# Adding a series of small marker loads on the sync queue, with their own SBUF buffer and semaphore

A Trainium2 kernel in Tile, reviewed for correctness before it was run.

## The reference

~~~python
import numpy as np
def setup_inputs():
    batch, n_heads, seq, head_dim = 8, 12, 1024, 64
    return {
        "attn_weights": np.random.randn(batch, n_heads, seq, seq).astype(np.float32),
        "v": np.random.randn(batch, n_heads, seq, head_dim).astype(np.float32),
    }
def reference(attn_weights: np.ndarray, v: np.ndarray) -> np.ndarray:
    return np.einsum('bhqs,bhsd->bhqd', attn_weights, v).astype(np.float32)
import numpy as _np_drawn
_drawn = setup_inputs
def setup_inputs():
    _np_drawn.random.seed(5946337)
    return _drawn()
~~~

## The kernel before

This version passed the check below.

~~~python
from contextlib import ExitStack
import concourse.bass as bass
import concourse.tile as tile
from concourse import bass_utils, mybir
from concourse.bass import ds, ts
from concourse._compat import with_exitstack
@with_exitstack
def kernel_body(
    ctx: ExitStack,
    tc: tile.TileContext,
    attn_weights: bass.AP,
    v: bass.AP,
    out: bass.AP,
):
    nc = tc.nc
    fp32 = mybir.dt.float32
    bf16 = mybir.dt.bfloat16
    PE, DVE, ACT = (getattr(mybir.EngineType, x) for x in ("PE", "DVE", "Activation"))
    B, H, Q, S = attn_weights.shape
    D = v.shape[-1]
    NH = B * H
    P = 128
    VH = 4
    VP = P // VH
    G = Q // VP // 2
    GH = G // 2
    HP = P // 2
    KW = S // (2 * P)
    SB = S // P
    V8 = 2 * VH
    VB = S // (P // V8) // SB
    VR = 32
    NV = NH // VH
    NU = 2 * NV
    HELD_FROM = NV - 8
    BY_SYNC = NV - 4
    NO = 8 + 2
    V_SLOT = 4
    V_AT_ONCE = 4
    V_LOADS = {2: 2, **{q: V_AT_ONCE for q in range(V_AT_ONCE, NV, V_AT_ONCE)}}
    HALVED = NU - 2
    TOGETHER = 8
    BURSTS = {8: ((0, 8),), 16: ((8, 2), (10, 6))}
    ENDS = [2 * q + 2 for q in BURSTS] + [HALVED]
    WHOLE = [n - m for m, n in zip([0] + ENDS, ENDS)]
    def slot(q):
        return q % NO
    attn_q = attn_weights.rearrange("b (hq four) (p r) s -> (b hq) (four p) (r s)", four=VH, p=VP)
    out_q = out.rearrange("b (hq four) (p r) d -> (b hq) (four p) (r d)", four=VH, p=VP)
    out_h = out.rearrange("b h q d -> (b h) q d")
    def out_n(q, fours):
        return out_h[ds(q * VH, fours * VH)].rearrange(
            "(n four) (p r) d -> (four p) n (r d)", four=VH, p=VP
        )
    v_h = v.rearrange("b h q d -> (b h) q d")
    def v_n(q, fours):
        return v_h[ds(q * VH, fours * VH)].rearrange(
            "(n eight) (p r) d -> (eight p) n (r d)", eight=V8, p=P // V8
        )
    def on_dve(g):
        return g % 8 in (0, 2, 4, 5, 7)
    def count_of(g):
        return sum(on_dve(x) == on_dve(g) for x in range(g + 1))
    PER_DVE = sum(on_dve(g) for g in range(G))
    PER_ACT = G - PER_DVE
    sem = tc.alloc_semaphore
    sb = lambda name, shape, dt: nc.alloc_sbuf_tensor(name, shape, dt).ap()
    ident = sb("ident", [P, P], fp32)
    spread = sb("spread", [P, V8, P + VB - 1], bf16)
    abf = [sb(f"abf{i}", [P, G, S], bf16) for i in range(2)]
    at = sb("at", [P, G, KW, P, 2], bf16)
    vr = sb("vr", [P, V_AT_ONCE // 2, VB, SB * D], bf16)
    vbf = sb("vbf", [P, SB, VH, D], bf16)
    ot = sb("ot", [P, GH, P], fp32)
    osb = sb("osb", [P, NO, 2 * G, D], fp32)
    v32 = osb[:, V_SLOT].rearrange("p r d -> p (r d)")
    v_first = v_n(0, 2)[:, 0].rearrange("p (half x) -> p half x", half=2)
    vr_first = vr[:, 0].rearrange("p (half b) x -> p half (b x)", half=2)
    bank = [nc.alloc_psum_tensor(f"bank{i}", [P, 512], fp32).ap() for i in range(8)]
    pt = [b.rearrange("p (k j) -> p k j", k=KW) for b in bank[:4]]
    po = bank[4:6]
    px = bank[6:8]
    s_abf = [sem(f"s_abf{i}") for i in range(2)]
    s_second = {n: sem(f"s_second{n}") for n in range(HALVED, NU)}
    s_v0, s_v, s_cast = sem("s_v0"), sem("s_v"), sem("s_cast")
    s_osb = sem("s_osb")
    s_held, s_end = sem("s_held"), sem("s_end")
    s_t = {True: sem("s_t_dve"), False: sem("s_t_act")}
    s_sp, s_m = sem("s_sp"), sem("s_m")
    s_back = sem("s_back")
    s_cp = [sem(f"s_cp{g}") for g in range(G - 4)]
    s_last, s_ot, s_vbf = sem("s_last"), sem("s_ot"), sem("s_vbf")
    s_out, s_fin = sem("s_out"), sem("s_fin")
    s_const, s_vr = sem("s_const"), sem("s_vr")
    s_half, s_free = sem("s_half"), sem("s_free")
    nc.sync.dma_start(out=v32, in_=v_first[:, 0])
    with tc.tile_critical(sync_engine=mybir.EngineType.Pool, no_gpsimd_drain=True):
        pe = nc.tensor
        def transpose_g(a, g, n):
            if g >= 4:
                pe.wait_ge(s_cp[g - 4], n)
            words = a[:, g].bitcast(fp32).rearrange("p (c k) -> p k c", k=KW)
            for k in range(KW):
                last = pe.matmul(
                    out=pt[g % 4][:, k],
                    lhsT=words[:, k],
                    rhs=ident,
                    is_transpose=True,
                    start=(k == 0),
                    stop=(k == KW - 1),
                )
            last.then_inc(s_t[on_dve(g)])
        def spread_v(n, banks):
            for pair in ((0, 2), (1, 3)):
                for b in range(VB):
                    for h in pair:
                        j = n % 2 * VH + h
                        rows = ds(j * (P // V8) // VR * VR, VR)
                        last = pe.matmul(
                            out=banks[h],
                            lhsT=spread[rows, j, ds(VB - 1 - b, P)],
                            rhs=vr[rows, n // 2, b],
                            start=(b == 0),
                            stop=(b == VB - 1),
                        )
                        if b == VB - 1:
                            last.then_inc(s_sp)
        def transpose_back(parts=((0, 4, px[0]), (4, 4, px[1]))):
            for j0, jn, ps in parts:
                for j in range(jn):
                    last = pe.matmul(
                        out=ps[:, ds(j * P, P)],
                        lhsT=ot[:, j0 + j],
                        rhs=ident,
                        is_transpose=True,
                        start=(j == 0),
                        stop=(j == jn - 1),
                    )
                last.then_inc(s_back)
        def multiply(outs, h, half):
            n = 0
            for kw in range(KW):
                for par in range(2):
                    last = pe.matmul(
                        out=outs,
                        lhsT=vbf[:, 2 * kw + par, h],
                        rhs=at[:, ds(half * GH, GH), kw, ds(h * VP, VP), par],
                        start=(n == 0),
                        stop=(n == SB - 1),
                    )
                    n += 1
            return last
        def pe_unit(i, n, both, loaded, it):
            pe.wait_ge(*loaded)
            for g in range(G):
                if g == GH:
                    pe.wait_ge(s_half, n)
                transpose_g(abf[i], g, n)
            pe.wait_ge(s_ot, both)
            if i == 0:
                pe.wait_ge(s_vr, it)
                which = pe.snap((it - 1) % V_AT_ONCE)
                with pe.If(which > 1):
                    with pe.If(which > 2):
                        spread_v(3, po + px)
                    with pe.Else():
                        spread_v(2, po + px)
                with pe.Else():
                    with pe.If(which > 0):
                        spread_v(1, po + px)
                    with pe.Else():
                        spread_v(0, po + px)
                pe.wait_ge(s_vbf, it * 4)
            transpose_back()
            pe.wait_ge(s_last, both)
            for hp in range(2):
                for h in range(2):
                    for half in range(2):
                        outs = po[hp][ds(half * D, D), ds(h * GH * VP, GH * VP)]
                        last = multiply(outs, 2 * hp + h, half)
                last.then_inc(s_m)
        pe.wait_ge(s_const, 4)
        with nc.Fori(1, NV + 1, 1, engines=(PE,)) as it:
            loaded = pe.snap(it * 16)
            second = pe.snap(it * 2)
            first = pe.snap(second - 1)
            both = pe.snap(it * 4)
            pe_unit(0, first, pe.snap(both - 2), (s_abf[0], loaded), it)
            pe_unit(1, second, both, (s_abf[1], loaded), it)
        pe.wait_ge(s_ot, 2 * (NU + 1))
        transpose_back()
        def engine(dve):
            eng = nc.vector if dve else nc.scalar
            copy = nc.vector.tensor_copy if dve else nc.scalar.copy
            per = PER_DVE if dve else PER_ACT
            e = 0 if dve else 1
            def spread_copy(h, ps, count):
                eng.wait_ge(s_sp, count)
                copy(
                    out=vbf[:, :, h], in_=ps.rearrange("p (k d) -> p k d", k=SB)
                ).then_inc(s_vbf)
            def back_copy(rows, j0, jn, ps, count):
                eng.wait_ge(s_back, count)
                return copy(
                    out=rows.rearrange("p (half j) d -> p j half d", half=2)[:, ds(j0, jn)],
                    in_=ps[:, ds(0, jn * P)].rearrange("p (j half d) -> p j half d", half=2, d=D),
                )
            def rows_of(n):
                return osb[:, slot(n // 2), ds(n % 2 * G, G)]
            def back_copies(rows, count, free=None):
                if free is not None:
                    eng.wait_ge(s_free, free)
                for k in range(2):
                    last = back_copy(rows, 4 * k, 4, px[k], count + k + 1)
                last.then_inc(s_out)
            def copy_g(g, count):
                eng.wait_ge(s_t[dve], count)
                ins = copy(
                    out=at[:, g].rearrange("c k j two -> c (k j two)"),
                    in_=bank[g % 4].bitcast(bf16),
                )
                if g < G - 4:
                    ins.then_inc(s_cp[g])
                elif g == (G - 1 if dve else G - 2):
                    ins.then_inc(s_last)
            def product(count):
                eng.wait_ge(s_m, count)
                copy(
                    out=ot.rearrange("c j (h p) -> c h j p", h=VH)[:, ds(2 * e, 2)],
                    in_=po[e].rearrange("c (h j p) -> c h j p", h=2, j=GH),
                ).then_inc(s_ot)
            mine = [g for g in range(G) if on_dve(g) == dve]
            def unit(n, base, rows, free):
                of_t, of_sp, of_back, of_m = base
                for g in mine:
                    copy_g(g, of_t + (n * per + count_of(g)))
                if n % 2 == 0:
                    spread_copy(e, po[e], of_sp + (2 * n + 2 * e + 2))
                    spread_copy(2 + e, px[e], of_sp + (2 * n + 2 * e + 2))
                if not dve:
                    back_copies(rows, of_back + 2 * n, free)
                product(of_m + (2 * n + e + 1))
            un = 4
            with nc.Fori(1, NU // un + 1, 1, engines=(DVE if dve else ACT,)) as it:
                base = [eng.snap(it * (un * k) - un * k) for k in (per, 2, 2, 2)]
                if dve:
                    for n in range(un):
                        unit(n, base, None, None)
                else:
                    first = eng.snap((it * 2 - 2) % NO)
                    second = eng.snap((it * 2 - 1) % NO)
                    before = eng.snap((it * 2 + (NO - 3)) % NO)
                    free = eng.snap(it + 0)
                    for n, q in enumerate((before, first, first, second)):
                        rows = osb[:, ds(q, 1), ds((n - 1) % 2 * G, G)].rearrange(
                            "p one r d -> p (one r) d"
                        )
                        unit(n, base, rows, free if n == 1 else None)
            k = 1 - e
            back_copy(rows_of(NU - 1), 4 * k, 4, px[k], 2 * NU + k + 1).then_inc(s_fin)
        nc.vector.memset(ident, 0.0).then_inc(s_const)
        nc.vector.memset(spread, 0.0).then_inc(s_const)
        for h in range(2):
            nc.vector.memset(ot[:, :, ds(h * HP, HP)], 0.0).then_inc(s_ot)
        for half in range(2):
            part = ds(half * (SB * D * VB // 4), SB * D * VB // 4)
            last = nc.vector.tensor_copy(out=vr_first[:, 0, part], in_=v32[:, part])
        last.then_inc(s_cast)
        engine(True)
        engine(False)
        nc.scalar.wait_ge(s_held, 16 * (BY_SYNC - HELD_FROM) // 2)
        pool = nc.gpsimd
        def load_attn(n):
            pieces = [(0, G)] if n < HALVED else [(0, GH), (GH, GH)]
            for g0, gn in pieces:
                pool.dma_start(
                    out=abf[n % 2][:, ds(g0, gn)].rearrange("p g s -> p (g s)"),
                    in_=attn_q[n // 2][:, ds((n % 2 * G + g0) * S, gn * S)],
                ).then_inc(s_abf[n % 2] if g0 == 0 else s_second[n], 16)
        def load_v(q, fours):
            pool.dma_start(
                out=vr[:, ds(q % V_AT_ONCE // 2, fours // 2)].rearrange("p n b x -> p n (b x)"),
                in_=v_n(q, fours),
            ).then_inc(s_v, 16)
        def store(q, fours, eng, done):
            eng.wait_ge(s_out, 2 * (q + fours) + 1)
            at_slot = osb[:, ds(slot(q), fours)].rearrange("p n r d -> p n (r d)")
            eng.dma_start(
                out=out_n(q, fours), in_=at_slot,
                **({"single_packet": True} if eng is pool and fours == 2 else {}),
            ).then_inc(done, 16)
        def store_2(q):
            store(q, 2, pool, s_held)
        load_attn(0)
        pool.dma_start(out=vr_first[:, 1], in_=v_first[:, 1]).then_inc(s_v0, 16)
        load_attn(1)
        tc.wait_critical_data_deps()
        pool.wait_ge(s_const, 2)
        pool.affine_select(
            out=ident,
            in_=ident,
            compare_op=mybir.AluOpType.not_equal,
            fill=1.0,
            base=0,
            pattern=[[-1, P]],
            channel_multiplier=1,
        ).then_inc(s_const)
        pool.wait_ge(s_const, 3)
        pool.affine_select(
            out=spread,
            in_=spread,
            compare_op=mybir.AluOpType.not_equal,
            fill=1.0,
            base=VB - 1,
            pattern=[[-P, V8], [-1, P + VB - 1]],
            channel_multiplier=VB,
        ).then_inc(s_const)
        for n in range(NU - 2):
            q, i = n // 2, n % 2
            if i == 0 and q + 1 in V_LOADS:
                pool.wait_ge(s_sp, 4 * (q + 1))
                load_v(q + 1, V_LOADS[q + 1])
            pool.wait_ge(s_t[True], (n + 1) * PER_DVE)
            load_attn(n + 2)
            if i == 0 and q % TOGETHER == 0 and 0 < q <= HELD_FROM:
                for q0, fours in BURSTS[q]:
                    store(q0, fours, pool, s_osb)
        for q in range(HELD_FROM, BY_SYNC, 2):
            store_2(q)
        pool.drain()
        nc.sync.sem_inc(s_free, NO // 2)
        nc.sync.sem_inc(s_half, WHOLE[0])
        nc.sync.wait_ge(s_cast, 1)
        nc.sync.wait_ge(s_v0, 16)
        nc.sync.sem_inc(s_vr, 2)
        for k in range(1, NV // 2):
            stored = 2 * (k - 1)
            if stored in BURSTS:
                done = list(BURSTS).index(stored)
                nc.sync.wait_ge(s_osb, 16 * sum(len(BURSTS[x]) for x in BURSTS if x <= stored))
                nc.sync.sem_inc(s_free, TOGETHER // 2)
                nc.sync.sem_inc(s_half, WHOLE[done + 1])
            if 2 * k in V_LOADS:
                nc.sync.wait_ge(s_v, 16 * (1 + list(V_LOADS).index(2 * k)))
                nc.sync.sem_inc(s_vr, V_LOADS[2 * k])
        for n in range(HALVED, NU):
            nc.sync.wait_ge(s_second[n], 16)
            nc.sync.sem_inc(s_half)
        nc.sync.wait_ge(s_osb, 16 * sum(len(x) for x in BURSTS.values()))
        store(NV - 4, 2, nc.sync, s_end)
        store(NV - 2, 1, nc.sync, s_end)
        nc.sync.wait_ge(s_fin, 2)
        nc.sync.wait_ge(s_out, NU)
        nc.sync.dma_start(
            out=out_q[NV - 1], in_=osb[:, slot(NV - 1)].rearrange("p r d -> p (r d)")
        ).then_inc(s_end, 16)
        landed = nc.scalar.alloc_register("landed")
        nc.scalar.reg_mov(landed, 16 * 3)
    tc.keep_in_program_order(nc.scalar.wait_ge(s_end, nc.scalar.snap(landed)))
    tc.keep_in_program_order(nc.scalar.sem_inc(s_end, 1))
_INS = ['attn_weights', 'v']
_OUTS = [((8, 12, 1024, 64), 'float32')]
def kernel(**inputs):
    import numpy as _np
    import concourse.bacc as _bacc
    import concourse.tile as _tile
    from concourse import mybir as _mybir
    from concourse.bass_utils import run_bass_kernel_spmd as _run
    nc = _bacc.Bacc("TRN2", target_bir_lowering=False, num_devices=1)
    arrays, args = {}, []
    for name in _INS:
        a = _np.ascontiguousarray(inputs[name])
        if a.dtype.kind in "iu":
            a = a.astype(_np.int64)
        arrays[f"in_{name}_dram"] = a
        args.append(nc.dram_tensor(f"in_{name}_dram", a.shape, _mybir.dt.from_np(a.dtype), kind="ExternalInput").ap())
    for i, (shape, dtype) in enumerate(_OUTS):
        dt = _mybir.dt.from_np(_np.dtype(dtype))
        args.append(nc.dram_tensor(f"out_{i}_dram", shape, dt, kind="ExternalOutput").ap())
    with _tile.TileContext(nc) as tc:
        kernel_body(tc, *args)
    r = _run(nc, [arrays], core_ids=[0])
    got = tuple(r.results[0][f"out_{i}_dram"] for i in range(len(_OUTS)))
    return got[0]
~~~

## The change

The change makes the moment when the first output burst has landed visible in a DMA trace. Once that burst is confirmed, the sync engine issues fifteen short loads of `v` rows into a scratch buffer, with 1 to 15 partitions and a distinct row length each, so that every load can be told apart. They count on a new semaphore that is collected before the final stores. The attention product and its outputs are meant to stay as they were.

~~~diff
--- before.py
+++ after.py
@@ -91,9 +91,11 @@
     s_cp = [sem(f"s_cp{g}") for g in range(G - 4)]
     s_last, s_ot, s_vbf = sem("s_last"), sem("s_ot"), sem("s_vbf")
     s_out, s_fin = sem("s_out"), sem("s_fin")
     s_const, s_vr = sem("s_const"), sem("s_vr")
-    s_half, s_free = sem("s_half"), sem("s_free")
+    s_half, s_free, s_mark = sem("s_half"), sem("s_free"), sem("s_mark")
+    mark = sb("mark", [16, 128], fp32)
+    v_rows = v.rearrange("b h q d -> (b h) (q d)")
     nc.sync.dma_start(out=v32, in_=v_first[:, 0])
     with tc.tile_critical(sync_engine=mybir.EngineType.Pool, no_gpsimd_drain=True):
         pe = nc.tensor
         def transpose_g(a, g, n):
@@ -339,15 +341,22 @@
                 done = list(BURSTS).index(stored)
                 nc.sync.wait_ge(s_osb, 16 * sum(len(BURSTS[x]) for x in BURSTS if x <= stored))
                 nc.sync.sem_inc(s_free, TOGETHER // 2)
                 nc.sync.sem_inc(s_half, WHOLE[done + 1])
+                if done == 0:
+                    for k in range(1, 16):
+                        words = 67 if k == 1 else 70 + k
+                        nc.sync.dma_start(
+                            out=mark[:k, :words], in_=v_rows[:k, :words]
+                        ).then_inc(s_mark, 16)
             if 2 * k in V_LOADS:
                 nc.sync.wait_ge(s_v, 16 * (1 + list(V_LOADS).index(2 * k)))
                 nc.sync.sem_inc(s_vr, V_LOADS[2 * k])
         for n in range(HALVED, NU):
             nc.sync.wait_ge(s_second[n], 16)
             nc.sync.sem_inc(s_half)
         nc.sync.wait_ge(s_osb, 16 * sum(len(x) for x in BURSTS.values()))
+        nc.sync.wait_ge(s_mark, 16 * 15)
         store(NV - 4, 2, nc.sync, s_end)
         store(NV - 2, 1, nc.sync, s_end)
         nc.sync.wait_ge(s_fin, 2)
         nc.sync.wait_ge(s_out, NU)
~~~

## The check

The check is the build for the chip, then a run in the instruction-level simulator with its race detector on. The run must end, and the outputs must be finite and agree with the reference within bounds. The ways it can end:

A. it passes
B. a data race: two accesses to the same memory (SBUF, PSUM or DRAM) that nothing orders, a PSUM bank conflict among them
C. a semaphore race: a wait that different increments can meet, or an increment or clear that is not ordered with a wait and can change what the wait sees
D. deadlock or hang: instructions wait on each other for ever, whether the build finds the cycle, the simulator stops, or the run times out
E. NaN or inf turns up in an output or on the way
F. wrong values: finite, but they differ from the reference by more than the check allows
G. a read of memory that was never written or still holds another tile's data, or an access out of bounds
H. the build refuses the kernel: no space, an operand or instruction that the hardware rules do not allow, or a check of the builder such as low-precision accumulation
I. the chip stops the program with an error

## The review, before the run

**Sizes.** NH = 96, so NV = 24 and NU = 48, and G = 16. `BURSTS` has keys 8 and 16. `V_LOADS` has keys 2, 4, 8, 12, 16 and 20.

**The reused loop name.** The inner `for k in range(1, 16)` overwrites the outer `k`. `done == 0` holds only at stored = 8, which is outer k = 5. Afterwards k is 15, and `if 2 * k in V_LOADS` tests 30 where it used to test 10. Neither is a key, so no `s_vr` increment is lost or added. The outer `for` then sets k to 6. The second burst (k = 9, `done` = 1) skips the block. The reuse is harmless with these shapes.

**Semaphore counts.** Fifteen DMAs add 16 each, which gives 240, and `nc.sync.wait_ge(s_mark, 16 * 15)` asks for 240. Only the full set of increments meets it, so sharing one semaphore is sound for this wait. There is no intermediate wait on `s_mark`.

**Deadlock.** The loads wait for nothing beyond the `s_osb` wait that was already there. They are issued after the `s_free` and `s_half` increments, so the engines are released first. No other engine waits on `s_mark`, and the final sync stores only start a little later. No cycle appears.

**Space.** Bytes per partition:
- ident 512, spread 2160
- abf 65536, at 32768
- vr 16384, vbf 4096
- ot 4096, osb 81920

The total is 207472. `mark` adds 512, giving 207984, below the roughly 208 KiB (212992 bytes) that the Trainium skill's SBUF page gives as usable. One more semaphore on about 36 is no problem.

**Shapes and bounds.** `v_rows` is [96, 65536]. The largest slice is [15, 85], inside `mark` [16, 128]. Both sides are fp32 with equal shapes, so no cast is asked of the sync queue.

**Uninitialised reads and numerics.** Nothing reads `mark`, so its unwritten part does no harm. `v` is only read. The path from `abf` through PSUM to `osb` is unchanged, as are its bank and slot waits.

**Ordering of writes to `mark`.** This is the place that deserves the least trust. Every load targets `out=mark[:k, :words]`, always from partition 0, column 0:
- k = 1 writes row 0, words 0 to 66.
- k = 2 writes rows 0 and 1, words 0 to 71.
- k = 3 writes rows 0 to 2, words 0 to 72, and so on up to k = 15.

Each load therefore rewrites bytes of all the earlier ones. Between two loads there is only `.then_inc(s_mark, 16)`, and sync does not wait before issuing the next. The wait for 240 comes after all fifteen have been issued. It orders the group against later sync instructions, but not the members against each other.

The shared sync queue does not supply the missing order. The Trainium skill's page "DMA: Bandwidth & Descriptors" says that two DMAs through one engine and queue are not ordered in their writes, and that the completion semaphore is the ordering available. It also says that the partition count sets how many SDMA engines a load uses. Loads of 1 to 15 partitions thus spread over different sets of engines.

This is a write-after-write overlap with no edge. That the bytes are never read makes it harmless to the output, but a race detector compares accesses and not uses. The older code offers no precedent: reloads of `abf` and `vr` wait through `s_t` or `s_sp`, and the output stores go to disjoint rows. The remaining doubt is whether the detector treats one issuing queue as a serial stream. If it does, nothing else here fails.

Disjoint regions of `mark` for each load, or a wait on `s_mark` between loads, would remove the question.

Chances: A 34%, B 58%, C 3%, D 1%, E 0.5%, F 0.5%, G 1%, H 1.5%, I 0.5%.

Forecast: B.

## The result

The version failed with a data race.

~~~text
RaceCondition: Single-core race (core 0)
WRITE(mark) without proper synchronization with prior op WRITE(mark) that updates s_mark to 16, but this WRITE only waited on s_mark >= 0. Both are SDMA packets (numbered per (queue, engine) ring, over the whole run, in the order their producers registered them): prior is packets on HWDGE queue of SP (qSPDynamicHW) engines 0 (#1 on engine 0); current is packets on HWDGE queue of SP (qSPDynamicHW) engines 0,1 (#2 on engine 0): same ring (engine 0), but no packet from #1 up to (not including) #2 carries DMB or WB, and a bit on the later packet itself orders nothing before it. Remedy: DMB or WB o [cut]
Prior Instruction I-1038 :  SP DMACopy out=[dt.float32@mark_set:[[128, 1], [1, 67]]] in=[dt.float32@in_v_dram_set:[[1, 1], [1, 67]]] queue=qSPDynamicHW mode=Copy oob_is_err=True cce_op=AluOpType.bypass single_packet=False ant_dge_precooked=True  update:S[s_mark]+=16
Current Instruction I-1039 :  SP DMACopy out=[dt.float32@mark_set:[[128, 2], [1, 72]]] in=[dt.float32@in_v_dram_set:[[65536, 2], [1, 72]]] queue=qSPDynamicHW mode=Copy oob_is_err=True cce_op=AluOpType.bypass single_packet=False ant_dge_precooked=True  update:S[s_mark]+=16
~~~

## The repair

A later version passed the same check. Against the failing version:

~~~diff
--- before.py
+++ after.py
@@ -93,7 +93,7 @@
     s_out, s_fin = sem("s_out"), sem("s_fin")
     s_const, s_vr = sem("s_const"), sem("s_vr")
     s_half, s_free, s_mark = sem("s_half"), sem("s_free"), sem("s_mark")
-    mark = sb("mark", [16, 128], fp32)
+    mark = sb("mark", [16, 16, 40], fp32)
     v_rows = v.rearrange("b h q d -> (b h) (q d)")
     nc.sync.dma_start(out=v32, in_=v_first[:, 0])
     with tc.tile_critical(sync_engine=mybir.EngineType.Pool, no_gpsimd_drain=True):
@@ -344,9 +344,9 @@
                 nc.sync.sem_inc(s_half, WHOLE[done + 1])
                 if done == 0:
                     for k in range(1, 16):
-                        words = 67 if k == 1 else 70 + k
+                        words = 19 if k == 1 else 20 + k
                         nc.sync.dma_start(
-                            out=mark[:k, :words], in_=v_rows[:k, :words]
+                            out=mark[:k, k, :words], in_=v_rows[:k, :words]
                         ).then_inc(s_mark, 16)
             if 2 * k in V_LOADS:
                 nc.sync.wait_ge(s_v, 16 * (1 + list(V_LOADS).index(2 * k)))
~~~

## Which parts matter

Each of these was run through the same check:

- only the part of the repair at lines 96 to 96 (from `mark = sb("mark", [16, 128], fp32)`) of the failing version: was refused by the build ("IndexError: slice (None, Some(67), None) for dimension 1 is out of range [0, 16] for [16, 16, 40] /   line 390, in kernel: kernel_body(tc, *args) /   line 349, in kernel_body: out=mark[:k, :words], in_=v_rows[:k, :words]")
- only the part of the repair at lines 347 to 349 (from `words = 67 if k == 1 else 70 + k`) of the failing version: was refused by the build ("IndexError: too many indices for AP: access pattern is 2-dimensional, but 3 were indexed /   line 390, in kernel: kernel_body(tc, *args) /   line 349, in kernel_body: out=mark[:k, k, :words], in_=v_rows[:k, :words]")

## Why

**The fault.** Inside the `if done == 0:` block, fifteen loads share one destination origin:

`out=mark[:k, :words], in_=v_rows[:k, :words]`

Every slice starts at partition 0, column 0. The widths come from `words = 67 if k == 1 else 70 + k`. Inner trip 1 writes row 0, words 0 to 66. Inner trip 2 writes rows 0 and 1, words 0 to 71. The two loads therefore share all 67 words of row 0, and each later load covers everything written before it.

Nothing orders one load's writes against the next. Each load only ends in `.then_inc(s_mark, 16)`. The one wait, `nc.sync.wait_ge(s_mark, 16 * 15)`, stands after the outer loop. It orders the whole group before the final stores, but no member before another.

**How the message arises.** The prior instruction has `[[128, 1], [1, 67]]`, which is inner trip 1. The current one has `[[128, 2], [1, 72]]`, which is inner trip 2, since 70 + 2 = 72. The first would bring `s_mark` to 16, while the second "only waited on s_mark >= 0".

Both loads use engine 0 of the sync queue: the first runs on engine 0 alone, the second on engines 0 and 1. The Trainium skill's page "DMA: Bandwidth & Descriptors" gives the engine count as the largest number up to 16 that divides the slowest dimension larger than 1. That yields 1 for 67 and 2 for two rows. The shared ring did not help, because the tool found that "no packet from #1 up to (not including) #2 carries DMB or WB".

**The repair.** `out=mark[:k, k, :words]` gives each load its own middle index, from 1 to 15, in `mark = sb("mark", [16, 16, 40], fp32)`. In flat columns, load k starts at 40k and writes at most 35 words, so no two loads share a byte. This is a cure: it removes the overlap and adds no ordering, and disjoint writes need none. The count of 240 on `s_mark` is unchanged.

The new widths, 19 and `20 + k`, do not separate the loads. They make the rows fit 40 words, where the old 67 to 85 would not. The one-row load should still use one engine.

**The partial runs.** Each half alone was refused by the build: the new shape rejects the old two-index slice, and the old shape rejects three indices. The two halves are thus needed together. No run separates the new widths from the new index.

The inner loop's reuse of the name `k` stays in the passing version and has no part in the failure.

**Not settled.** The report names one pair and is cut in its remedy. Later pairs overlap by the same arithmetic but were not reported. Keeping the old destination and waiting on `s_mark` for the running total before each next load would also supply an edge; this was not run.

## On a chip

Probably only the checker objects. The Trainium skill's DMA page says writes of two DMAs on one queue are not ordered, so the overlap is real, but by the code every load puts the same `v_rows[r, c]` at `mark[r, c]` and nothing reads `mark`, so either order leaves the same bytes and the output untouched. No chip run is shown.

## The review in hindsight

The review was right in letter and in place. The deciding step was to write out the regions: "Each load therefore rewrites bytes of all the earlier ones", and then to notice that the wait for 240 "orders the group against later sync instructions, but not the members against each other". The tool reported the first pair of that list.

It left 34% on a pass because it did not know "whether the detector treats one issuing queue as a serial stream". The report answers that for two writes: even on one ring, the completion order of two DMAs' writes is not assumed where no wait intervenes and no packet from the earlier one up to (not including) the later one carries DMB or WB.

One detail was loose. It said "the partition count sets how many SDMA engines a load uses". The page speaks of the slowest dimension larger than 1. Its ground for harmlessness to the output, that the bytes are never read, holds; that overlapping loads write identical values is a further point it did not state. Neither affects the forecast.

## What to carry to other kernels

When a loop issues several DMAs into one buffer, write out the region of each and look for overlap, even if the buffer is scratch that nobody reads. One wait for the total after the loop orders the group against what follows on the engine that waits, not its members against each other, and sharing an issuing queue or ring does not order their writes either. Give each transfer its own disjoint region, or wait on the earlier one's full semaphore count before issuing the next.
